# A change to a kernel

A Trainium2 kernel in Tile. Each change is traced through the code before it is run; then its result is given, and at the end why.

## The inputs

From the reference program:

~~~python
D_MODEL = 1024
BATCH = 1
SEQ = 1024
DEPTH = 2
MIX_WIDTH = D_MODEL
POOL_WIDTH = D_MODEL // 4
SG_WIDTH = D_MODEL // 4
SB_WIDTH = D_MODEL // 2
POOL_WINDOWS = (2, 4, 8, 16)
N_POOL_GROUPS = len(POOL_WINDOWS)
POOL_GW = POOL_WIDTH // N_POOL_GROUPS
CHUNK = 128
SG_HEADS = 4
SG_HD = SG_WIDTH // SG_HEADS
SB_HD = 64
SB_HEADS = SB_WIDTH // SB_HD
Q_BLOCK = 128
IN_COLS = POOL_WIDTH + 2 * SG_WIDTH + 3 * SB_WIDTH
D_FF = 4 * D_MODEL
EPS = 1e-6
kernel_name = "hybrid_pool_sgmlp_stickbreak_block"
_drawn_inputs = setup_inputs
def setup_inputs(seed: int = 0) -> dict:
    key = jax.random.key(seed)
    ks = jax.random.split(key, 16)
    f32 = jnp.float32
    nrm = lambda k, shape, s: jax.random.normal(k, shape, f32) * s
    return {
        "x": jax.random.normal(ks[0], (BATCH, SEQ, D_MODEL), f32),
        "norm1": 1.0 + nrm(ks[1], (DEPTH, D_MODEL), 0.02),
        "w_in": nrm(ks[2], (DEPTH, D_MODEL, IN_COLS), D_MODEL ** -0.5),
        "pool_w": nrm(ks[3], (DEPTH, N_POOL_GROUPS, POOL_GW, POOL_GW), POOL_GW ** -0.5),
        "pool_scale": 1.0 + nrm(ks[4], (DEPTH, POOL_WIDTH), 0.02),
        "sg_norm": 1.0 + nrm(ks[5], (DEPTH, SG_WIDTH), 0.02),
        "sg_w": nrm(ks[6], (DEPTH, SG_HEADS, CHUNK, CHUNK), 0.5 * CHUNK ** -0.5),
        "sg_b": 1.0 + nrm(ks[7], (DEPTH, SG_HEADS, CHUNK), 0.1),
        "w_out": nrm(ks[8], (DEPTH, MIX_WIDTH, D_MODEL), MIX_WIDTH ** -0.5),
        "norm2": 1.0 + nrm(ks[9], (DEPTH, D_MODEL), 0.02),
        "w_up": nrm(ks[10], (DEPTH, D_MODEL, D_FF), D_MODEL ** -0.5),
        "w_down": nrm(ks[11], (DEPTH, D_FF, D_MODEL), 0.5 * D_FF ** -0.5),
        "final_norm": 1.0 + nrm(ks[12], (D_MODEL,), 0.02),
    }
def setup_inputs(seed=0):
    import zlib
    import numpy as np
    out = dict(_drawn_inputs(seed))
    spreads = {}
    factors = {'norm1': 3.154, 'pool_scale': 6.15, 'sg_norm': 8.0, 'norm2': 4.087, 'final_norm': 2.892}
    for name, (base, spread) in spreads.items():
        noise = np.random.default_rng([zlib.crc32(name.encode()), seed]).standard_normal(out[name].shape)
        drawn = base * np.exp(spread * noise) if base else spread * noise
        out[name] = __import__('jax').numpy.asarray(drawn.astype(out[name].dtype))
    for name, factor in factors.items():
        out[name] = (out[name] * factor).astype(out[name].dtype)
    return out
~~~

## The kernel

This version passes the check below. Parts that the changes do not touch are left out, as marked.

~~~python
import concourse.bass as bass
import concourse.tile as tile
from concourse import mybir
from concourse.masks import make_identity
F32 = mybir.dt.float32
F32R = mybir.dt.float32r
AF = mybir.ActivationFunctionType
ALU = mybir.AluOpType
PSUM = bass.MemoryType.PSUM
P = 128
S = 1024
D = 1024
KT = D // P
CH = 512
NB = S // P
DEPTH = 2
# ... lines 17 to 24 stand in the diff
GELU_A = 0.044715
GELU_B = 1.5957691216057308
ISQ = 0.125
C_N1 = 0
C_N2 = C_N1 + DEPTH * KT
C_NF = C_N2 + DEPTH * KT
C_PS = C_NF + KT
C_IC = C_PS + DEPTH * 2
C_END = C_IC + 2 * PADW
def trunk_kernel(tc, xT, w_in, w_out, w_up, w_down, pool_w, sgw, sgb, sgn, cst, outT):
    nc = tc.nc
    per = tc.alloc_tile_pool(name="per", bufs=1) if False else None
    from contextlib import ExitStack
    with ExitStack() as ctx:
        per = ctx.enter_context(tc.tile_pool(name="per", bufs=1))
        pps = ctx.enter_context(tc.tile_pool(name="pps", bufs=1, space=PSUM))
        ident = per.tile([P, P], F32, name="ident")
        make_identity(nc, ident)
        ones = per.tile([P, 2], F32, name="ones")
        nc.vector.memset(ones, 1.0)
        mhalf = per.tile([P, 4], F32, name="mhalf")
        nc.vector.memset(mhalf, -0.5)
        cs = per.tile([P, C_END], F32, name="cs")
        nc.sync.dma_start(cs, cst)
        uid = [0]
        def nm(s):
            uid[0] += 1
            return f"{s}_{uid[0]}"
        def t512(tag, bufs, dt=F32, pool=None):
            return (pool or per).tile([P, CH], dt, tag=tag, name=nm(tag), bufs=bufs)
        def tmp():
# ... lines 56 to 62 stand in the diff
        xh, xl, rbc, rst = {}, {}, {}, {}
        acc = {}
        def split(hi, lo, src):
            nc.scalar.copy(hi, src)
            nc.vector.tensor_sub(lo, src, hi.bitcast(F32))
        def put_x(k, c, src, gain):
            g = cs[:, gain + k : gain + k + 1]
            h = t512("xh", 16, F32R)
            nc.scalar.activation(h, src, AF.Copy, scale=g)
            lo = t512("xl", 16, F32R)
            nc.vector.scalar_tensor_tensor(
                out=lo, in0=src, scalar=g, in1=h.bitcast(F32), op0=ALU.mult, op1=ALU.subtract
            )
            xh[k, c], xl[k, c] = h, lo
# ... lines 77 to 90 stand in the diff
            for b in range(4):
                for i, a in enumerate(acc[c]):
                    nc.tensor.matmul(
                        ps[:, 2 * b : 2 * b + 2], a[:, b * P : (b + 1) * P], ones, start=i == 0, stop=i == n - 1
                    )
            r = per.tile([P, 4], F32, tag="rst", name=nm("rst"), bufs=4)
            nc.vector.tensor_scalar(
                out=r, in0=ps[:, 0:8].rearrange("p (b two) -> p b two", two=2)[:, :, 0],
                scalar1=1.0 / D, scalar2=EPS, op0=ALU.mult, op1=ALU.add,
            )
            nc.gpsimd.tensor_tensor(out=r, in0=r, in1=mhalf, op=ALU.pow)
            pb = psm()
            for b in range(4):
                nc.tensor.matmul(pb[:, b * P : (b + 1) * P], r[:, b : b + 1].broadcast_to([P, P]), ident, start=True, stop=True)
            bc = t512("rbc", 3)
            nc.scalar.copy(bc, pb)
            rst[c], rbc[c] = r, bc
        def load_w(src, pool=None, tag="w", bufs=2):
            raw = per.tile([P, D], F32, tag="raw", name=nm("raw"), bufs=2)
            nc.sync.dma_start(raw, src)
            pool = pool or per
            h = pool.tile([P, D], F32R, tag=tag + "h", name=nm(tag + "h"), bufs=bufs)
            lo = pool.tile([P, D], F32R, tag=tag + "l", name=nm(tag + "l"), bufs=bufs)
            split(h, lo, raw)
            return h, lo
        def mm3(ps, wx, first, last):
            n = len(wx)
            for i, ((ah, al), (bh, bl)) in enumerate(wx):
                nc.tensor.matmul(ps, ah, bh, start=first and i == 0, stop=False)
                nc.tensor.matmul(ps, ah, bl, start=False, stop=False)
                nc.tensor.matmul(ps, al, bh, start=False, stop=last and i == n - 1)
        def proj(w, c):
            ps = psj()
            mm3(
                ps,
                [((w[0][:, k * P : (k + 1) * P], w[1][:, k * P : (k + 1) * P]), (xh[k, c], xl[k, c])) for k in range(KT)],
# ... lines 127 to 192 stand in the diff
                            sc = rst[c][:, o : o + 1]
                            nc.scalar.activation(t[:, o, :, 0:64], p3, AF.Copy, scale=sc)
                            nc.vector.scalar_tensor_tensor(
# ... lines 196 to 231 stand in the diff
                    prev, res = None, {}
                    for kc in ((0, 1) if c == 0 else (1,)):
                        lo = o * P if kc == c else 0
                        w = CH - lo
                        z = ap.tile([P, CH], F32, tag="z", name=nm("z"), bufs=3)
                        kt = kx[pr, h, kc]
                        nc.tensor.matmul(z[:, 0:w], qh[pr, h, c][:, qs], kt[:, lo:CH], start=True, stop=False)
                        nc.tensor.matmul(z[:, 0:w], ql[pr, c][HI[h], qs], kt[HI[h], lo:CH], start=False, stop=True)
                        s = t512("s", NS, F32, at)
                        a = t512("a", NA, F32, at)
                        nc.scalar.activation(s[:, lo:CH], z[:, 0:w], AF.Sigmoid, scale=-ISQ)
                        nc.scalar.activation(a[:, lo:CH], z[:, 0:w], AF.Sigmoid, scale=ISQ)
                        if prev is None:
                            for t, fill in ((s, 1.0), (a, 0.0)):
                                nc.gpsimd.affine_select(
                                    out=t[:, lo : lo + P], in_=t[:, lo : lo + P], pattern=[[1, P]],
                                    compare_op=ALU.is_gt, fill=fill, base=0, channel_multiplier=-1,
                                )
                        else:
                            nc.gpsimd.tensor_mul(a[:, 0:1], a[:, 0:1], prev[:, CH - 1 : CH])
                        sl = s[:, lo:CH]
                        nc.vector.tensor_tensor_scan(
                            sl, sl, sl, 1.0 if prev is None else prev[:, CH - 1 : CH], ALU.mult, ALU.bypass
                        )
                        eng = MUL[turn[0] % len(MUL)]
                        turn[0] += 1
                        eng.tensor_mul(a[:, lo + 1 : CH], a[:, lo + 1 : CH], s[:, lo : CH - 1])
# ... lines 259 to 318 stand in the diff
                return pop_.tile([P, CH], F32, tag="po", name=nm("po"), bufs=4)
            def psg():
                return pop_.tile([P, CH], F32, tag="pg", name=nm("pg"), bufs=2)
            misc[0] = psg
            yq = tc.tile_pool(name=f"yq{l}", bufs=1, side="right", reuse_waits="tile")
            yq_ = yq.__enter__()
            yh, yl = {}, {}
            def split_y(half):
                for k in range(4):
                    for c in (1, 0):
                        if half == 1:
                            src = yatt[k, c]
                        elif k < 2:
                            src = pa[k][:, c * CH : (c + 1) * CH]
                        else:
                            src = xu[k - 2, c]
                        h, lo = t512("yh", 8, F32R, yq_), t512("yl", 8, F32R, yq_)
                        split(h, lo, src)
# ... lines 337 to 343 stand in the diff
                            ps = pso()
                            mm3(
                                ps,
                                [
                                    (
                                        tuple(t[:, (me * 4 + k) * P : (me * 4 + k + 1) * P] for t in w),
                                        (yh[4 * half + k, c], yl[4 * half + k, c]),
                                    )
                                    for k in range(4)
                                ],
                                True, True,
                            )
                            evac(m, c, ps)
            x1 = {}
            def first(m, c, ps):
                xr = tmp()
                nc.sync.dma_start(xr, xres[l, m, c])
                x1[m, c] = t512("xh", 16)
                nc.vector.tensor_add(x1[m, c], ps, xr)
            with tc.tile_pool(name=f"mx{l}", bufs=1, reuse_waits="tile") as mx:
                def big(dt=F32):
# ... lines 365 to 388 stand in the diff
                        nc.vector.tensor_mul(xu[pr, c], ps, rbc[c])
                pw = tmp()[:, 0:256].rearrange("p (i d) -> p i d", i=2)
                nc.gpsimd.memset(pw, 0.0)
                for g in range(4):
                    r = slice((g % 2) * 64, (g % 2) * 64 + 64)
                    nc.sync.dma_start(pw[r, g // 2, r], pool_w[l, g])
                pwh = mx.tile([P, 2, P], F32R, name="pwh")
                nc.scalar.copy(pwh, pw)
                pwl = mx.tile([P, 2, P], F32R, name="pwl")
                nc.vector.tensor_sub(pwl, pw, pwh.bitcast(F32))
                for i in range(2):
                    a = pa[i]
                    cur, ln, wdw = a, S + PADW, 1
                    sums = {}
                    while wdw < WINDOWS[i][1]:
                        rows = slice(64, 128) if 2 * wdw == WINDOWS[i][1] else slice(0, 128)
                        nx = big()
                        ln -= wdw
                        nc.gpsimd.tensor_add(nx[rows, 0:ln], cur[rows, 0:ln], cur[rows, wdw : wdw + ln])
                        cur = nx
                        wdw *= 2
                        sums[wdw] = cur
                    E0 = S - PADW
                    for e in range(2):
                        rows = slice(64 * e, 64 * e + 64)
                        win = WINDOWS[i][e]
                        sm = sums[win]
                        ic = cs[rows, C_IC + i * PADW : C_IC + (i + 1) * PADW]
                        nc.vector.tensor_mul(sm[rows, E0:S], sm[rows, E0:S], ic)
                        nc.vector.tensor_sub(a[rows, E0:S], sm[rows, E0:S], a[rows, E0:S])
                        nc.vector.scalar_tensor_tensor(
                            out=a[rows, 0:E0], in0=sm[rows, 0:E0], scalar=1.0 / win, in1=a[rows, 0:E0],
                            op0=ALU.mult, op1=ALU.subtract,
                        )
                    dh = big(F32R)
                    nc.scalar.copy(dh[:, 0:S], a[:, 0:S])
                    dl = big(F32R)
                    nc.vector.tensor_sub(dl[:, 0:S], a[:, 0:S], dh[:, 0:S].bitcast(F32))
                    psc = cs[:, C_PS + 2 * l + i : C_PS + 2 * l + i + 1]
                    for c in (1, 0):
                        csl = slice(c * CH, (c + 1) * CH)
                        ps = psg()
                        mm3(ps, [((pwh[:, i, :], pwl[:, i, :]), (dh[:, csl], dl[:, csl]))], True, True)
                        nc.scalar.activation(a[:, csl], ps, AF.Copy, scale=psc)
                sw = tmp().rearrange("p (h t) -> p h t", h=4)
                nc.sync.dma_start(sw, sgw[l])
                nc.gpsimd.affine_select(
                    out=sw, in_=sw, pattern=[[0, 4], [-1, P]], compare_op=ALU.is_ge, fill=0.0,
                    base=0, channel_multiplier=1,
                )
                swh = mx.tile([P, 4, P], F32R, name="swh")
                nc.scalar.copy(swh, sw)
# ... lines 441 to 446 left out
                def gelu(dst, src, t):
                    nc.gpsimd.tensor_mul(t, src, src)
                    nc.gpsimd.tensor_scalar(out=t, in0=t, scalar1=GELU_A, scalar2=1.0, op0=ALU.mult, op1=ALU.add)
                    nc.gpsimd.tensor_mul(t, t, src)
                    nc.scalar.activation(t, t, AF.Sigmoid, scale=GELU_B)
                    nc.vector.tensor_mul(dst, src, t)
                for c in (1, 0):
                    x = xg[c]
                    t = big()[:, 0:S]
                    gelu(x, x, t)
                    ss = mx.tile([P, 4], F32, tag="ss", name=nm("ss"), bufs=2)
                    for o in range(4):
                        nc.scalar.activation(
                            t[:, o * 256 : (o + 1) * 256], x[:, o * 256 : (o + 1) * 256], AF.Square,
                            accum_out=ss[:, o : o + 1],
                        )
                    nc.vector.tensor_scalar(out=ss, in0=ss, scalar1=1.0 / 256, scalar2=EPS, op0=ALU.mult, op1=ALU.add)
                    nc.gpsimd.tensor_tensor(out=ss, in0=ss, in1=mhalf, op=ALU.pow)
                    for o in range(4):
                        sl = slice(o * 256, (o + 1) * 256)
                        nc.vector.scalar_tensor_tensor(
                            out=x[:, sl], in0=x[:, sl], scalar=ss[:, o : o + 1], in1=gn, op0=ALU.mult, op1=ALU.mult
                        )
                    vh = big(F32R)
                    nc.scalar.copy(vh[:, 0:S], x)
                    vl = big(F32R)
                    nc.vector.tensor_sub(vl[:, 0:S], x, vh[:, 0:S].bitcast(F32))
                    for pr in range(2):
                        u = xu[pr, c]
                        gelu(u, u, t512("gt", 3, F32, mx))
                        g = t512("gt", 3, F32, mx)
                        for b2 in range(2):
                            ps = psg()
                            for e in range(2):
                                o = 2 * b2 + e
                                vs = slice(o * 256 + pr * P, o * 256 + pr * P + P)
                                rhs = tuple(
                                    w_[:, 2 * pr : 2 * pr + 2, :].rearrange("p h t -> p (h t)") for w_ in (swh, swl)
                                )
                                mm3(ps[:, 256 * e : 256 * e + 256], [((vh[:, vs], vl[:, vs]), rhs)], True, True)
                            p4 = ps.rearrange("p (b h t) -> p b h t", b=2, h=2)
                            for h in range(2):
                                rows = slice(64 * h, 64 * h + 64)
                                nc.vector.tensor_add(
                                    g[rows, 256 * b2 : 256 * b2 + 256].rearrange("p (b t) -> p b t", b=2),
                                    p4[rows, :, h, :],
                                    sb[rows, pr, :].unsqueeze(1).broadcast_to([64, 2, P]),
                                )
                        nc.gpsimd.tensor_mul(u, u, g)
                split_y(1)
                out_proj(1, first)
            xap = tc.tile_pool(name=f"xa{l}", bufs=1, reuse_waits="tile")
            xap_ = xap.__enter__()
            xa = {}
            def second(m, c, ps):
                xa[m, c] = t512("xa", 16, F32, xap_)
                nc.vector.tensor_add(xa[m, c], ps, x1[m, c])
                put_x(m, c, xa[m, c], C_N2 + l * KT)
                add_sq(m, c, xa[m, c])
            split_y(0)
            out_proj(0, second)
            yq.__exit__(None, None, None)
            yp.__exit__(None, None, None)
            misc[0] = psg
            with tc.tile_pool(name=f"ml{l}", bufs=1, reuse_waits="tile") as ml:
                for c in (1, 0):
                    rms(c)
                for g in range(NFT // GRP):
# ... lines 515 to 521 stand in the diff
                            nc.vector.scalar_tensor_tensor(
                                out=r, in0=ps, scalar=0.0, in1=rbc[c], op0=ALU.max, op1=ALU.mult
                            )
                            h = t512("ah", 8, F32R, ml)
                            nc.scalar.activation(h, r, AF.Square)
                            nc.gpsimd.tensor_mul(r, r, r)
                            lo = t512("al", 8, F32R, ml)
# ... lines 529 to 538 stand in the diff
                            ps,
                            [((wd[f][0][:, msl], wd[f][1][:, msl]), (ah[f, c], al[f, c])) for f in range(GRP)],
                            True, True,
                        )
                        nc.vector.tensor_add(xa[m, c], ps, xa[m, c])
                        if last:
                            if l < DEPTH - 1:
                                put_x(m, c, xa[m, c], C_N1 + (l + 1) * KT)
                                nc.sync.dma_start(xres[l + 1, m, c], xa[m, c])
                            add_sq(m, c, xa[m, c])
                            if l == DEPTH - 1 and m == KT - 1:
                                rms(c)
                                for k in range(KT):
                                    o = tmp()
                                    nc.vector.scalar_tensor_tensor(
                                        out=o, in0=xa[k, c], scalar=cs[:, C_NF + k : C_NF + k + 1], in1=rbc[c],
                                        op0=ALU.mult, op1=ALU.mult,
                                    )
                                    nc.sync.dma_start(outT[k * P : (k + 1) * P, c * CH : (c + 1) * CH], o)
            xap.__exit__(None, None, None)
            pop.__exit__(None, None, None)
def _layout(i):
    import numpy as np
    f = lambda a: np.ascontiguousarray(a)
    x = i["x"]
    w_in = i["w_in"]
    L = w_in.shape[0]
    def mtiles(w):
        r, c = w.shape[1:]
        return w.reshape(L, r // P, P, c // P, P).transpose(0, 3, 2, 1, 4).reshape(L, c // P, P, r)
    def vtiles(w):
        c = w.shape[2]
        return w.reshape(L, 2, 4, P, c // 256, 256).transpose(0, 4, 1, 3, 2, 5).reshape(L, c // 128, P, 1024)
    out = {}
    out["xT"] = f(x[0, ::-1].T)
    out["w_in"] = f(np.concatenate([
        mtiles(w_in[:, :, 768:1280]),
        mtiles(w_in[:, :, 1280:1792]),
        mtiles(w_in[:, :, 0:256]),
        mtiles(w_in[:, :, 256:512]),
        vtiles(w_in[:, :, 1792:2304]),
        vtiles(w_in[:, :, 512:768]),
    ], axis=1))
    wo = i["w_out"].reshape(L, 2, 4, P, 4, 2, P)
    out["w_out"] = f(wo.transpose(0, 1, 4, 3, 5, 2, 6).reshape(L, 8, P, 1024))
    out["w_up"] = f(mtiles(i["w_up"]))
    out["w_down"] = f(i["w_down"].reshape(L, NFT, P, D))
    out["pool_w"] = f(i["pool_w"])
    out["sgw"] = f(i["sg_w"][:, :, ::-1, ::-1].transpose(0, 3, 1, 2))
    sgb = i["sg_b"][:, :, ::-1].reshape(L, 2, 2, 1, P)
    out["sgb"] = f(np.broadcast_to(sgb, (L, 2, 2, 64, P)).transpose(0, 2, 3, 1, 4).reshape(L, P, 2, P))
# ... lines 590 to 600 left out
def kernel(**inputs):
# ... lines 602 to 607 left out
    for name, a in arrs.items():
        arrays[f"in_{name}"] = a
        args.append(nc.dram_tensor(f"in_{name}", a.shape, mybir.dt.from_np(a.dtype), kind="ExternalInput").ap())
    args.append(nc.dram_tensor("out_T", (D, S), F32, kind="ExternalOutput").ap())
# ... lines 612 to 614 left out
    return r.results[0]["out_T"].T[::-1][None].copy()
~~~

## The check

Each version is built for the chip and then run in the instruction-level simulator with its race detector on. The run must end, and the outputs must be finite and agree with the reference within bounds. A version can fail by a data race, a semaphore race, a deadlock, NaN or inf, wrong values, a read of memory that it has not written, or a refusal by the build. The simulator fills memory that was never written with NaN and refuses most reads of bytes that still belong to an earlier tile. Tile gives a tile its slot at its first write; tiles of one tag take their slots in the order in which the code first writes them, while other ready work may be reordered; a deadlock over slots is found when the kernel is built. The race detector takes semaphore waits and drains, with what follows from them, as order. Queue order serves between TensorE's matmuls and transposes, except in the row-tile case below; on another engine it does not order a compute instruction's write after an earlier compute instruction's read, whatever the distance. It also counts as data races, when nothing orders them, two engines on one PSUM bank and 32-partition quadrant, reads included; two matmuls from different row tiles of one tiling mode into one bank and quadrant; and two Pool instructions in which different Q7 cores both read or both write the same 16 partitions, the cores being counted from each operand's start partition. A wait on an engine's compute instruction covers its earlier compute instructions. Most reads of SBUF or PSUM bytes last written under another tensor's name are refused, padding included.

## Change 1, to the kernel above

~~~diff
--- before.py
+++ after.py
@@ -17,8 +17,18 @@
 NFT = 32
 GRP = 4
 NS = 4
-NA = 7
+NA = 8
 NBIG = 4
+BLK = (15, 11, 7, 3)
+def SCHED(fill, spread, vs, p0, v_steps, qk_steps):
+    fill[0] = p0[0:1] + vs[0:4]
+    fill[1] = p0[1:2]
+    fill[2] = vs[4:6]
+    fill[3] = vs[6:8]
+    spread(qk_steps(1), 4, 8)
+    spread(v_steps(1) + qk_steps(2), 8, 16)
+    spread(qk_steps(3), 16, 24)
+MULS = "pv"
 EPS = 1e-6
 WINDOWS = ((2, 4), (8, 16))
 PADW = 16
@@ -56,7 +66,7 @@
             return t512("tmp", 4)
         def psj():
             return pps.tile([P, CH], F32, tag="pj", name=nm("pj"), bufs=2)
-        MUL = (nc.gpsimd, nc.vector)
+        MUL = tuple({"p": nc.gpsimd, "v": nc.vector}[e] for e in MULS)
         misc = [None]
         def psm():
             return misc[0]()
@@ -77,14 +87,17 @@
         def add_sq(k, c, src, two=None):
             if k == 0:
                 acc[c] = []
-            if len(acc[c]) <= int(two is not None):
-                acc[c].append(t512("rbc", 3, F32, two if acc[c] else None))
-                nc.scalar.activation(acc[c][-1], src, AF.Square)
+            new = len(acc[c]) <= int(two is not None)
+            if new:
+                acc[c].append(t512("th", 2, F32, two) if acc[c] else t512("rbc", 3))
+            a = acc[c][k % len(acc[c])]
+            sq = a if new else tmp()
+            if two is None or k % 2:
+                nc.scalar.activation(sq, src, AF.Square)
             else:
-                sq = tmp()
-                nc.scalar.activation(sq, src, AF.Square)
-                a = acc[c][k % len(acc[c])]
-                (nc.vector if two and k % 2 else nc.gpsimd).tensor_add(a, a, sq)
+                nc.gpsimd.tensor_mul(sq, src, src)
+            if not new:
+                (nc.vector if two is not None and k % 2 else nc.gpsimd).tensor_add(a, a, sq)
         def rms(c):
             ps = psm()
             n = len(acc[c])
@@ -127,66 +140,67 @@
                 True, True,
             )
             return ps
-        def proj_tok(w2, c, evac):
-            for o in range(4):
+        def proj_tok(w2, c, o, out):
+            for k in range(KT):
+                xs_ = tuple(t[k, c][:, o * P : (o + 1) * P] for t in (xh, xl))
+                ws_ = tuple(t[:, (k % 4) * 256 : (k % 4 + 1) * 256] for t in w2[k // 4])
+                mm3(out, [(xs_, ws_)], k == 0, k == KT - 1)
+        def tok_steps(w2, start, evac):
+            bank = []
+            def step(c, o):
+                if o == 0:
+                    start(c)
                 if o % 2 == 0:
-                    ps = psj()
-                out = ps[:, (o % 2) * 256 : (o % 2) * 256 + 256]
-                mm3(
-                    out,
-                    [
-                        (
-                            (xh[k, c][:, o * P : (o + 1) * P], xl[k, c][:, o * P : (o + 1) * P]),
-                            tuple(t[:, (k % 4) * 256 : (k % 4 + 1) * 256] for t in w2[k // 4]),
-                        )
-                        for k in range(KT)
-                    ],
-                    True, True,
-                )
-                evac(o, out)
-        misc[0] = psj
+                    bank.append(psj())
+                out = bank[-1][:, (o % 2) * 256 : (o % 2) * 256 + 256]
+                proj_tok(w2, c, o, out)
+                evac(c, o, out)
+            return [lambda c=c, o=o: step(c, o) for c in (1, 0) for o in range(4)]
         xd = ctx.enter_context(tc.tile_pool(name="xd", bufs=1, space=bass.MemoryType.DRAM))
         xres = {}
         for k in range(KT):
             for c in (1, 0):
                 xres[0, k, c] = xT[k * P : (k + 1) * P, c * CH : (c + 1) * CH]
                 xres[1, k, c] = xd.tile([P, CH], F32, tag=f"xd{k}{c}", name=f"xd_{k}_{c}")
-        def load_v(l, hf):
-            return [load_w(w_in[l, 12 + 2 * hf + i]) for i in range(2)]
-        with tc.tile_pool(name="st", bufs=1) as st:
-            xs = {}
-            def load_x(c, ks):
-                for k in ks:
-                    xs[k, c] = st.tile([P, CH], F32, name=nm("xs"))
-                    nc.sync.dma_start(xs[k, c], xres[0, k, c])
-            def use_x(c, ks):
-                for k in ks:
-                    put_x(k, c, xs[k, c], C_N1)
-                    add_sq(k, c, xs[k, c], st)
-            load_x(1, range(2))
-            w2 = load_v(0, 0)
-            load_x(1, range(2, 8))
-            use_x(1, range(8))
-            rms(1)
-            load_x(0, range(8))
-            use_x(0, range(8))
+        order = []
+        for l in range(DEPTH):
+            order += [w_in[l, i] for i in (4, 0, 12, 13, 5, 1, 14, 15, 6, 2, 7, 3, 8, 9, 16, 17, 10, 11)]
+            order += [w_out[l, i] for i in (4, 5, 6, 7, 0, 1, 2, 3)]
+            order += [w_up[l, i] for i in range(NFT)]
+        ready = []
+        def prefetch():
+            if order:
+                ready.append(load_w(order.pop(0)))
+        def next_w():
+            if not ready:
+                prefetch()
+            w = ready.pop(0)
+            prefetch()
+            return w
         for l in range(DEPTH):
             yp = tc.tile_pool(name=f"yp{l}", bufs=1, side="right", reuse_waits="tile")
             yp_ = yp.__enter__()
             yatt = {}
+            arp = tc.tile_pool(name=f"ar{l}", bufs=1, side="right", reuse_waits="tile")
+            ar = arp.__enter__()
             with (
-                tc.tile_pool(name=f"ar{l}", bufs=1, side="right", reuse_waits="tile") as ar,
                 tc.tile_pool(name=f"at{l}", bufs=1, reuse_waits="tile") as at,
                 tc.tile_pool(name=f"ap{l}", bufs=1, space=PSUM, reuse_waits="tile") as ap,
             ):
-                v2 = {}
                 misc[0] = lambda: ap.tile([P, CH], F32, tag="z", name=nm("z"), bufs=3)
-                def do_v(hf, c, w2):
-                    for pr in (2 * hf, 2 * hf + 1):
-                        v2[pr, c] = (at if pr == 3 else ar).tile(
-                            [P, 4, 2, P], F32R, tag=("v0", "v1", "v0", "v3")[pr], name=nm("v"), bufs=2
-                        )
-                    def evac(o, ps):
+                v2, kx, qh, ql = {}, {}, {}, {}
+                HI = (slice(0, 64), slice(64, 128))
+                LO = (slice(64, 128), slice(0, 64))
+                def v_steps(hf):
+                    w2 = []
+                    def start(c):
+                        if not w2:
+                            w2.extend((next_w(), next_w()))
+                        for pr in (2 * hf, 2 * hf + 1):
+                            v2[pr, c] = (at if pr == 3 else ar).tile(
+                                [P, 4, 2, P], F32R, tag=("v0", "v1", "v0", "v3")[pr], name=nm("v"), bufs=2
+                            )
+                    def evac(c, o, ps):
                         for i in range(2):
                             t = v2[2 * hf + i, c]
                             p3 = ps[:, i * P : (i + 1) * P].rearrange("p (h d) -> p h d", h=2)
@@ -196,36 +210,37 @@
                                 out=t[:, o, :, 64:128], in0=p3, scalar=sc,
                                 in1=t[:, o, :, 0:64].bitcast(F32), op0=ALU.mult, op1=ALU.subtract,
                             )
-                    proj_tok(w2, c, evac)
-                kx, qh, ql = {}, {}, {}
-                HI = (slice(0, 64), slice(64, 128))
-                LO = (slice(64, 128), slice(0, 64))
-                def do_qk(pr):
-                    wk = load_w(w_in[l, 4 + pr])
-                    for c in (1, 0):
-                        ps = proj(wk, c)
-                        t = tmp()
-                        nc.vector.tensor_mul(t, ps, rbc[c])
-                        for h in range(2):
-                            kt = t512(f"kx{pr % 2}", 4, F32R, at if pr % 2 else ar)
-                            nc.scalar.copy(kt[HI[h]], t[HI[h]])
-                            nc.vector.tensor_sub(kt[LO[h]], t[HI[h]], kt[HI[h]].bitcast(F32))
-                            kx[pr, h, c] = kt
-                    wq = load_w(w_in[l, pr])
-                    for c in (1, 0):
-                        ps = proj(wq, c)
-                        t = tmp()
-                        nc.vector.tensor_mul(t, ps, rbc[c])
-                        qlo = t512("ql", 2, F32R, at)
-                        for h in range(2):
-                            qt = t512("qh", 4, F32R, at)
-                            nc.scalar.copy(qt[HI[h]], t[HI[h]])
-                            nc.gpsimd.tensor_scalar(
-                                out=qt[LO[h]], in0=t[HI[h]], scalar1=1.0, scalar2=0.0, op0=ALU.mult, op1=ALU.add
-                            )
-                            nc.vector.tensor_sub(qlo[HI[h]], t[HI[h]], qt[HI[h]].bitcast(F32))
-                            qh[pr, h, c] = qt
-                        ql[pr, c] = qlo
+                    return tok_steps(w2, start, evac)
+                def k_evac(pr, c, ps):
+                    t = tmp()
+                    nc.vector.tensor_mul(t, ps, rbc[c])
+                    for h in range(2):
+                        kt = t512(f"kx{pr % 2}", 4, F32R, at if pr % 2 else ar)
+                        nc.scalar.copy(kt[HI[h]], t[HI[h]])
+                        nc.vector.tensor_sub(kt[LO[h]], t[HI[h]], kt[HI[h]].bitcast(F32))
+                        kx[pr, h, c] = kt
+                def q_evac(pr, c, ps):
+                    t = tmp()
+                    nc.vector.tensor_mul(t, ps, rbc[c])
+                    qlo = t512("ql", 2, F32R, at)
+                    for h in range(2):
+                        qt = t512("qh", 4, F32R, at)
+                        nc.scalar.copy(qt[HI[h]], t[HI[h]])
+                        nc.gpsimd.tensor_scalar(
+                            out=qt[LO[h]], in0=t[HI[h]], scalar1=1.0, scalar2=0.0, op0=ALU.mult, op1=ALU.add
+                        )
+                        nc.vector.tensor_sub(qlo[HI[h]], t[HI[h]], qt[HI[h]].bitcast(F32))
+                        qh[pr, h, c] = qt
+                    ql[pr, c] = qlo
+                def qk_steps(pr):
+                    w = []
+                    def step(c, evac, new):
+                        if new:
+                            w.append(next_w())
+                        evac(pr, c, proj(w[-1], c))
+                    return [
+                        lambda c=c, evac=evac: step(c, evac, c == 1) for evac in (k_evac, q_evac) for c in (1, 0)
+                    ]
                 def sticks(pr, h, i):
                     c, o = divmod(i, 4)
                     qs = slice(o * P, (o + 1) * P)
@@ -259,60 +274,92 @@
                         prev = s
                         res[kc] = a
                     return res
-                def attend(pr):
-                    for c in (1, 0):
-                        y = t512("y", 8, F32, yp_)
-                        yatt[pr, c] = y
-                        for j in ((3, 2) if c == 1 else (1, 0)):
-                            for h in range(2):
-                                aw = [sticks(pr, h, 2 * j + e) for e in range(2)]
-                                po = ap.tile([P, CH], F32, tag="av", name=nm("av"), bufs=1)
-                                kbs = [2 * j + 1, 2 * j] + list(range(2 * j + 2, NB))
-                                for u in range(0, len(kbs), 2):
-                                    pt = ap.tile([P, CH], F32, tag="t", name=nm("t"), bufs=2)
-                                    wd, spans = 0, []
-                                    for kb in kbs[u : u + 2]:
-                                        st = wd
-                                        for qq in range(2):
-                                            if kb < 2 * j + qq:
-                                                continue
-                                            kc, ko = divmod(kb, 4)
-                                            nc.tensor.transpose(
-                                                pt[:, wd : wd + P], aw[qq][kc][:, ko * P : (ko + 1) * P], ident
-                                            )
-                                            wd += P
-                                        spans.append((kb, st, wd))
-                                    th = t512("th", 2, F32R, at)
-                                    nc.scalar.copy(th[:, 0:wd], pt[:, 0:wd])
-                                    tl = t512("tl", 2, F32R, at)
-                                    nc.vector.tensor_sub(tl[:, 0:wd], pt[:, 0:wd], th[:, 0:wd].bitcast(F32))
-                                    for kb, b0, b1 in spans:
-                                        vv = v2[pr, kb // 4][:, kb % 4, h, :]
-                                        out = po[:, 0 : b1 - b0]
-                                        nc.tensor.matmul(out, vv, th[:, b0:b1], start=kb == kbs[0], stop=False)
-                                        nc.tensor.matmul(out, vv, tl[:, b0:b1], start=False, stop=kb == kbs[-1])
-                                ysl = slice((j % 2) * 256, (j % 2) * 256 + 256)
-                                yt = at.tile([P, 256], F32, tag="yt", name=nm("yt"), bufs=2)
-                                nc.scalar.copy(yt[HI[h]], po[LO[h], 0:256])
-                                nc.vector.tensor_add(y[HI[h], ysl], po[HI[h], 0:256], yt[HI[h]])
+                def attend(pr, c, j, h, aw):
+                    po = ap.tile([P, CH], F32, tag="av", name=nm("av"), bufs=1)
+                    kbs = [2 * j + 1, 2 * j] + list(range(2 * j + 2, NB))
+                    for u in range(0, len(kbs), 2):
+                        pt = ap.tile([P, CH], F32, tag="t", name=nm("t"), bufs=2)
+                        wd, spans = 0, []
+                        for kb in kbs[u : u + 2]:
+                            b0 = wd
+                            for qq in range(2):
+                                if kb < 2 * j + qq:
+                                    continue
+                                kc, ko = divmod(kb, 4)
+                                nc.tensor.transpose(pt[:, wd : wd + P], aw[qq][kc][:, ko * P : (ko + 1) * P], ident)
+                                wd += P
+                            spans.append((kb, b0, wd))
+                        th = t512("th", 2, F32R, at)
+                        nc.scalar.copy(th[:, 0:wd], pt[:, 0:wd])
+                        tl = t512("tl", 2, F32R, at)
+                        nc.vector.tensor_sub(tl[:, 0:wd], pt[:, 0:wd], th[:, 0:wd].bitcast(F32))
+                        for kb, b0, b1 in spans:
+                            vv = v2[pr, kb // 4][:, kb % 4, h, :]
+                            out = po[:, 0 : b1 - b0]
+                            nc.tensor.matmul(out, vv, th[:, b0:b1], start=kb == kbs[0], stop=False)
+                            nc.tensor.matmul(out, vv, tl[:, b0:b1], start=False, stop=kb == kbs[-1])
+                    if (pr, c) not in yatt:
+                        yatt[pr, c] = t512("y", 8, F32, yp_)
+                    ysl = slice((j % 2) * 256, (j % 2) * 256 + 256)
+                    yt = at.tile([P, 256], F32, tag="yt", name=nm("yt"), bufs=2)
+                    nc.scalar.copy(yt[HI[h]], po[LO[h], 0:256])
+                    nc.vector.tensor_add(yatt[pr, c][HI[h], ysl], po[HI[h], 0:256], yt[HI[h]])
                 turn = [0]
-                if l > 0:
-                    w2 = load_v(l, 0)
-                    rms(1)
-                do_v(0, 1, w2)
+                xs = {}
+                def load_x(c, ks):
+                    for k in ks:
+                        xs[k, c] = t512(*(("a", NA) if len(xs) % 12 < 8 else ("s", NS)), F32, at)
+                        nc.sync.dma_start(xs[k, c], xres[0, k, c])
+                def use_x(c):
+                    for k in range(KT):
+                        put_x(k, c, xs[k, c], C_N1)
+                    for k in range(KT):
+                        add_sq(k, c, xs[k, c], at)
+                if l == 0:
+                    load_x(1, range(1))
+                    prefetch()
+                    load_x(1, range(1, 4))
+                    prefetch()
+                    load_x(1, range(4, 8))
+                    use_x(1)
+                    load_x(0, range(8))
+                wkq = [ready.pop(0) if ready else next_w() for _ in range(2)]
+                pkq = [psj(), psj()]
+                for k in range(KT):
+                    for w, ps in zip(wkq, pkq):
+                        mm3(ps, [(tuple(t[:, k * P : (k + 1) * P] for t in w), (xh[k, 1], xl[k, 1]))], k == 0, k == KT - 1)
+                rms(1)
+                if l == 0:
+                    use_x(0)
                 rms(0)
-                do_v(0, 0, w2)
-                do_qk(0)
-                attend(0)
-                do_qk(1)
-                attend(1)
-                w2 = load_v(l, 1)
-                for c in (1, 0):
-                    do_v(1, c, w2)
-                do_qk(2)
-                attend(2)
-                do_qk(3)
-                attend(3)
+                k_evac(0, 1, pkq[0])
+                q_evac(0, 1, pkq[1])
+                units = [(pr, c, j, h) for pr in range(4) for c, j in ((1, 3), (1, 2), (0, 1), (0, 0)) for h in range(2)]
+                fill = {}
+                def spread(steps, lo, hi):
+                    cost = [BLK[units[n][2]] for n in range(lo, hi)]
+                    done, tot = 0, 0
+                    for n in range(lo, hi):
+                        tot += cost[n - lo]
+                        upto = -(-len(steps) * tot // sum(cost))
+                        fill.setdefault(n, []).extend(steps[done:upto])
+                        done = upto
+                vs = v_steps(0)
+                p0 = [
+                    lambda: k_evac(0, 0, proj(wkq[0], 0)),
+                    lambda: q_evac(0, 0, proj(wkq[1], 0)),
+                ]
+                SCHED(fill, spread, vs, p0, v_steps, qk_steps)
+                pend = None
+                for n, (pr, c, j, h) in enumerate(units):
+                    aw = [sticks(pr, h, 2 * j + e) for e in range(2)]
+                    if pend is not None:
+                        attend(*pend)
+                    for f in fill.get(n, ()):
+                        f()
+                    pend = (pr, c, j, h, aw)
+                attend(*pend)
+            arp.__exit__(None, None, None)
             pop = tc.tile_pool(name=f"po{l}", bufs=1, space=PSUM, reuse_waits="tile")
             pop_ = pop.__enter__()
             def pso():
@@ -337,7 +384,7 @@
                         yh[4 * half + k, c], yl[4 * half + k, c] = h, lo
             def out_proj(half, evac):
                 for mp in range(4):
-                    w = load_w(w_out[l, half * 4 + mp])
+                    w = next_w()
                     for me in range(2):
                         m = 2 * mp + me
                         for c in (1, 0):
@@ -365,24 +412,24 @@
                     return mx.tile([P, S + PADW], dt, tag="big", name=nm("big"), bufs=NBIG)
                 pa, xg, xu = [], {}, {}
                 for i in range(2):
-                    w = load_w(w_in[l, 8 + i])
+                    w = next_w()
                     a = yq_.tile([P, S + PADW], F32, tag="pa", name=nm("pa"), bufs=2)
                     nc.vector.memset(a[:, S : S + PADW], 0.0)
                     for c in (1, 0):
                         ps = proj(w, c)
                         nc.vector.tensor_mul(a[:, c * CH : (c + 1) * CH], ps, rbc[c])
                     pa.append(a)
-                w2 = load_v(l, 2)
-                for c in (1, 0):
+                w2 = []
+                def gstart(c):
+                    if not w2:
+                        w2.extend((next_w(), next_w()))
                     xg[c] = yq_.tile([P, S], F32, tag="xg", name=nm("xg"), bufs=2)
-                    proj_tok(
-                        w2, c,
-                        lambda o, ps: nc.scalar.activation(
-                            xg[c][:, o * 256 : (o + 1) * 256], ps, AF.Copy, scale=rst[c][:, o : o + 1]
-                        ),
-                    )
+                def gevac(c, o, ps):
+                    nc.scalar.activation(xg[c][:, o * 256 : (o + 1) * 256], ps, AF.Copy, scale=rst[c][:, o : o + 1])
+                for f in tok_steps(w2, gstart, gevac):
+                    f()
                 for pr in range(2):
-                    w = load_w(w_in[l, 10 + pr])
+                    w = next_w()
                     for c in (1, 0):
                         ps = proj(w, c)
                         xu[pr, c] = t512("xu", 4, F32, yq_)
@@ -515,7 +562,7 @@
                     last = g == NFT // GRP - 1
                     ah, al = {}, {}
                     for f in range(GRP):
-                        w = load_w(w_up[l, g * GRP + f])
+                        w = next_w()
                         for c in (1, 0):
                             ps = proj(w, c)
                             r = tmp()
@@ -529,10 +576,10 @@
                             nc.vector.tensor_sub(lo, r, h.bitcast(F32))
                             ah[f, c], al[f, c] = h, lo
                     wd = [load_w(w_down[l, g * GRP + f], ml, "d", 4) for f in range(GRP)]
-                    order = [(m, c) for m in range(KT) for c in (1, 0)]
+                    mcs = [(m, c) for m in range(KT) for c in (1, 0)]
                     if last and l == DEPTH - 1:
-                        order = [(m, c) for c in (1, 0) for m in range(KT)]
-                    for m, c in order:
+                        mcs = [(m, c) for c in (1, 0) for m in range(KT)]
+                    for m, c in mcs:
                         ps = pso()
                         msl = slice(m * P, (m + 1) * P)
                         mm3(
~~~

### Trace

1. Hunks in order.
- Constants: `NA` 7 to 8 (tag `a`, 2 KiB per slot); new `BLK`, `SCHED`, `MULS`.
- `MUL` is built from a string.
- `add_sq`: the second accumulator moves to tag `th`; squares are split between ScalarE and Pool.
- `proj_tok` becomes one output block, and `tok_steps` yields eight closures over tag `pj`.
- Pool `st`, `load_v` and the early x block go; `order`, `ready`, `prefetch`, `next_w` come in over tags `raw`, `wh`, `wl`.
- `ar` is opened by hand and closed after the `at` block.
- `do_v` and `do_qk` become `v_steps`, `k_evac`, `q_evac`, `qk_steps`.
- `attend` handles one unit; x is loaded into tags `a` and `s`; `wkq`, `pkq`, `units`, `fill` and the delayed `pend` loop follow.
- `out_proj`, the pool, gate and up-projection parts take weights through `next_w`; `order` is renamed `mcs` in the MLP.

2. `MUL`: "pv" gives `(nc.gpsimd, nc.vector)`, the old tuple. Closed.

3. Space in the attention phase, in bytes per partition. `per`: xh 32768, xl 32768, tmp 8192, rbc 6144, raw 8192, wh 8192, wl 8192, ident 512, cs 76*4 = 304, the small tiles under 256. That is about 105300. `at`: s 8192, a 16384, ql 4096, qh 8192, kx1 8192, v3 8192, th 4096, tl 4096, yt 2048 = 63488. `ar`: v0 8192, v1 8192, kx0 8192 = 24576. `yp`: 16384. The sum is about 209750. The Trainium skill's SBUF page gives about 208 KiB usable, 212992 bytes. It fits with some 3 KiB left, padding of small tiles included.

4. `load_x`: does the x staging overrun its slots? Tile 0 to 7 (c=1) go to `a` with 8 slots, 8 to 11 (c=0, k 0 to 3) to `s` with 4, and 12 to 15 give 0 to 3 modulo 12, so `a` again. Tiles 12 to 15 wait for the c=1 tiles, whose readers are in `use_x(1)`, written earlier. No cycle.

5. `add_sq` with `at`: k=0 appends an `rbc` tile and Pool writes its square. k=1 has `len 1 <= 1`, appends a `th` tile, and since `acc[c]` then has length 2, `a = acc[c][1]`; ScalarE writes it. k=2 uses a tmp and adds on Pool to acc 0. k=7 adds on VectorE to acc 1. Every accumulator is written before its add. Both `th` tiles are read in `rms` before attention needs the tag. The operands are SBUF, so Pool may read them.

6. Weight order for l=0: the list starts 4, 0, 12, 13, 5, 1. Consumption is K0, Q0, V0 pair, K1, Q1, V1 pair, matching `vs`, `qk_steps(1)`, `v_steps(1)`, `qk_steps(2)`. The identities are right. What about slots? `load_w(src, pool=None, tag="w", bufs=2)`: two `wh` slots and two `wl` slots.

7. Slots of `wh` by hand, l=0. Two `prefetch()` calls load w4 into slot 0 and w0 into slot 1. `wkq = [ready.pop(0) if ready else next_w() ...]` pops both with no further prefetch. `pkq = [psj(), psj()]` takes pj#1 and pj#2. The c=1 matmuls read both weights, and `k_evac(0, 1, pkq[0])`, `q_evac(0, 1, pkq[1])` release both banks. Both weights remain alive: `p0[0]` reads `wkq[0]` and `p0[1]` reads `wkq[1]` later.

8. Where do those last reads stand? `fill[0] = p0[0:1] + vs[0:4]` and `fill[1] = p0[1:2]`. Unit 0 thus runs p0[0], then V steps (c=1, o=0..3); unit 1 runs p0[1].
- p0[0]: `proj(wkq[0], 0)` writes pj#3 and is evacuated. w4 is released; slot 0 is free.
- vs[0]: `start` runs `w2.extend((next_w(), next_w()))`. The first call finds `ready` empty, loads w12 into slot 0, pops it, and prefetches w13. w13 needs slot 1, still held by w0 until p0[1]'s matmuls finish. The second call pops w13 and prefetches w5, which waits behind w12.

9. Can the scheduler move p0[1] ahead of the V work, so that w0 is released? Its matmuls write a new `pj` tile. The `pj` writes in code order are: p0[0] pj#3, vs[0] and vs[1] pj#4, vs[2] and vs[3] pj#5, p0[1] pj#6. With `bufs=2`, and with tiles of one tag first written in code order, pj#6 must take a slot given up by pj#4 or pj#5.

10. Can pj#4 be given up before w13 arrives? In `proj_tok`, `w2[k // 4]` selects w12 for k=0..3 and w13 for k=4..7, `stop` coming at k=7. Both pj#4 blocks need w13 before `evac` can read finished values. pj#5 has the same k loop, so it also needs w13.

11. The circle: w13's split writes wait for w0's slot; w0's slot waits for p0[1]'s eight k-steps; those wait for a `pj` slot; both `pj` slots are held by V blocks that wait for w13. Could a different slot be used? The third weight w12 holds slot 0 and is itself read by vs[2] and by the later c=0 steps vs[4:8], so it is not free. The `raw` tag does not help: it has two slots and only holds the staged copy before `split`. `rms` uses `misc[0]`, tag `z`, so it does not touch `pj`.

12. Does anything earlier in unit 0 stop the trace? `sticks(0, 0, 7)` and `(0, 0, 6)` use kx[0,0,1] and qh[0,0,1], both written by the c=1 evacs. `pend` is None, so no attend. Layer 1 is the same: `ready` holds w4, `wkq` pops it, and `next_w` is not called for that trip. For its second trip `ready` is empty, so `next_w()` loads w0 and also prefetches w12, which must wait for p0[0]. The same hold on w0 follows.

13. Step 12's layer 1 depends on layer 0 completing, so it adds nothing to the forecast. Remaining places, briefly: `attend` creates `yatt` at its first write and keeps its halves disjoint by `ysl`; the delayed unit holds its `a` tiles, up to 4, beside at most 4 new ones, within `NA` = 8; `arp` exits after `at` and before `yq` opens on the right side, so the right stack order holds. No fault found there.

14. Weighing: the slot circle is formed from dependencies and tag order alone, so no schedule avoids it, and it is met while slots are assigned at build, before any simulated value or race. Space fits. The forecast is a deadlock over tags `wh`/`wl` and `pj` in layer 0's first unit.

Verdict before the run: it deadlocks (chance of passing: 4 in 100).

### Result

The version deadlocked.

~~~text
DeadlockException: Deadlock detected!
Tile wh_102_428 (needed by I-430, InstTensorCopy from kernel.py::76) is waiting for a slot of tag 'wh' of pool 'per' (bufs=2); all of that tag's slots are held by wh_99_422, wh_9_118.
Tile pj_123_597 (needed by I-598, InstMatmult from kernel.py::132) is waiting for a slot of tag 'pj' of pool 'pps' (bufs=2); all of that tag's slots are held by pj_109_440, pj_110_497.
Tile raw_177_921 (needed by I-922, InstDMACopy from kernel.py::123) is waiting for a slot of tag 'raw' of pool 'per' (bufs=2); all of that tag's slots are held by raw_101_426, raw_104_432.
Tile th_150_765 (needed by I-766, InstTensorCopy from kernel.py::293) is waiting for a slot of tag 'th' of pool 'at0' (bufs=2); all of that tag's slots are held by th_119_585, th_136_664.
Tile t_170_893 (needed by I-894, InstMatmult from kernel.py::289) is waiting for a slot of tag 't' of pool 'ap0' (bufs=2); all of that tag's slots are held by t_149_761, t_152_773.
If the tiles on a line above must be live at the same time, raise bufs= for their tag or give some of them another tag.
  line 659, in kernel: with tile.TileContext(nc) as tc:
~~~

## Trying a fix

Step 11 found this circle. `wh_102` is w13, waiting on `wh_99` (w12) and `wh_9` (w0); `pj_123` is `p0[1]`'s bank, waiting on V banks `pj_109` and `pj_110`. `p0[1]` must precede `vs[0]`, so the line `fill[1] = p0[1:2]` goes.

~~~diff
--- before.py
+++ after.py
@@ -22,6 +22,5 @@
 BLK = (15, 11, 7, 3)
 def SCHED(fill, spread, vs, p0, v_steps, qk_steps):
-    fill[0] = p0[0:1] + vs[0:4]
-    fill[1] = p0[1:2]
+    fill[0] = p0[0:2] + vs[0:4]
     fill[2] = vs[4:6]
     fill[3] = vs[6:8]
~~~

Both c=0 projections now read w4 and w0 before any V bank is requested, so w12 and w13 can take both slots. Layer 1 follows the same order. Tile counts and space do not change. In units 4 to 31 each weight is released before its slot is needed; `q_evac(3, 0)`, placed in unit 22, must wait for unit 23's reads of `qh` and `ql`, which need nothing from it. A race hidden by the deadlock remains the main risk. Chance of passing: 87 in 100.

The patched version passed the check.

The run confirms that the order cures the fault through both layers; nothing ran on a chip. It gives up part of the spread: `p0[1]` moves to unit 0 and unit 1 has no filler. The forecast's "In units 4 to 31 each weight is released before its slot is needed" is false: unit 8's second `next_w()` asks for w6's slot while w14 and w15 hold both, and that wait ends without a circle. The statement that `p0[1]` must precede `vs[0]` is stricter than this circle asks. By the code, `p0[1]` only has to stand before `vs[2]`: `p0[0]`'s bank is evacuated, so `p0[1]` can take that slot while the first V bank holds the other. That order was not run.

## Why change 1 failed

A tile's last reader must not need a slot whose present holder waits for that tile's successor. The rule comes from Tile's slots at first write, in code order within a tag, together with `bufs=2`. Before the change the code finished the projections that read a weight before it wrote the load that needed that weight's slot. The patch cures the fault for the check.

On a chip. The build stops while the instructions are being ordered, so no program exists and nothing reaches a chip.

The trace in hindsight. The forecast was right. Steps 8 to 11 decided it, and the message shows their circle. Step 3's space sum recounts to about 209750 bytes. Step 12's layer 1 circle was not run: the failing build stopped in layer 0, and the patched version has the new order in both layers. Step 11 treated `raw` only as no help; the message shows it blocked too, likely as a consequence. Step 13's claims for attention and the pool exits fit the patched version's pass.

To carry over. When a schedule change delays the last reader of a weight, list for each tag involved the tiles in code order and ask whether, when that reader's own output tile needs a slot, all slots of its tag are held by tiles that need the tile waiting for the weight's slot. Here the SBUF tag `wh` and the PSUM tag `pj` had to be followed together.
